# A change to a kernel

A Trainium2 kernel in Tile. Each change is traced through the code before it is run; then its result is given, and at the end why.

## The inputs

From the reference program:

~~~python
D_MODEL = 1024
BATCH = 1
SEQ = 256
DEPTH = 2
GRID_W = 64
CTX_LEN = 256
EPS = 1e-6
N_BRANCH = 3
D_CONV_MIX = D_MODEL
SSD_D_INNER = D_MODEL
SSD_HEADDIM = 64
SSD_HEADS = SSD_D_INNER // SSD_HEADDIM
SSD_GROUPS = 2
SSD_STATE = 128
SSD_CHUNK = 128
XBC_DIM = SSD_D_INNER + 2 * SSD_GROUPS * SSD_STATE
NA_HEADS = 16
NA_HEAD_DIM = 64
NA_WIDTH = NA_HEADS * NA_HEAD_DIM
NA_KH = 8
NA_KW = 16
ROPE_BASE = 10000.0
D_FF = 4 * D_MODEL
IN_SPLITS = (D_CONV_MIX, D_CONV_MIX, D_CONV_MIX, SSD_D_INNER, XBC_DIM, 2 * SSD_HEADS, NA_WIDTH, NA_WIDTH, NA_WIDTH, N_BRANCH * D_MODEL)
IN_COLS = sum(IN_SPLITS)
IN_NAMES = ('conv_b', 'conv_c', 'conv_x', 'ssd_z', 'ssd_xbc', 'ssd_dt', 'na_q', 'na_k', 'na_v', 'gate')
kernel_name = 'hybrid_dit_conv_ssd_na_block'
_first_inputs = setup_inputs
_narrow_inputs = setup_inputs
~~~

The reference program's inputs, by name, type and shape:

~~~text
x: float32 [1, 256, 1024]
c: float32 [1, 1024]
ctx: float32 [1, 256, 1024]
c_ctx: float32 [1024]
w_ada: float32 [2, 1024, 6144]
b_ada: float32 [2, 6144]
norm1_w: float32 [2, 1024]
w_in: float32 [2, 1024, 11808]
conv_mix_w: float32 [2, 3, 1024]
ssd_conv_w: float32 [2, 3, 1536]
ssd_conv_b: float32 [2, 1536]
ssd_a_log: float32 [2, 2, 16]
ssd_dt_bias: float32 [2, 2, 16]
ssd_d: float32 [2, 2, 16]
ssd_norm_w: float32 [2, 1024]
na_rpb: float32 [2, 16, 15, 31]
w_br_conv: float32 [2, 1024, 1024]
w_br_ssd: float32 [2, 1024, 1024]
w_br_na: float32 [2, 1024, 1024]
w_out: float32 [2, 1024, 1024]
norm2_w: float32 [2, 1024]
w_ff1: float32 [2, 1024, 4096]
w_ff2: float32 [2, 4096, 1024]
final_norm_w: float32 [1024]
~~~

## The kernel

This version passes the check below. Parts that the changes do not touch are left out, as marked.

~~~python
import math
from contextlib import ExitStack
import numpy as np
import concourse.bass as bass
import concourse.tile as tile
from concourse import mybir
from concourse.masks import make_identity
F32 = mybir.dt.float32
F32R = mybir.dt.float32r
I32 = mybir.dt.int32
BF16 = mybir.dt.bfloat16
AF = mybir.ActivationFunctionType
ALU = mybir.AluOpType
AX = mybir.AxisListType
PSUM = bass.MemoryType.PSUM
P = 128
DEPTH = 2
D = 1024
KT = D // P
L = 256
CTX = 256
T = L + CTX
H = 16
EPS = 1e-6
FILL = -1.0e30
EB = 3
GRID_W = 64
NA_KH, NA_KW = 8, 16
C_CONVB, C_CONVC, C_CONVX, C_Z, C_XBC, C_DT = 0, 1024, 2048, 3072, 4096, 5632
C_Q, C_K, C_V, C_GATE = 5664, 6688, 7712, 8736
XBC = (8, 9, 0, 1, 2, 3, 4, 5, 6, 7, 10, 11)
NG = 3
FS = 1
FF = 2
AT = ((0, 1, 1), (0, 1, 1))
EACT = (0, 4)
RATE = (0.96, 0.7)
# ... lines 38 to 48 left out
        for _ in range((0, 1, 1, 1, 1, 1, 1, 2)[j]):
# ... lines 50 to 59 left out
ORDER = granule_order()
GIDX = {n: i for i, n in enumerate(ORDER)}
V_BADA, V_N1, V_N2, V_CM, V_SW, V_SB, V_D, V_SN, V_FN, NV = 0, 48, 56, 64, 88, 124, 136, 152, 160, 168
class Fill:
    def __init__(self):
        self.q = []
    def add(self, gen):
        self.q.append(gen)
    def step(self, n=1):
        for _ in range(n):
            while self.q:
                try:
                    next(self.q[0])
                    break
                except StopIteration:
                    self.q.pop(0)
            else:
                return
    def drain(self):
        while self.q:
            self.step()
    def tick(self, rate):
        self.i = getattr(self, "i", 0.0) + rate
        while self.i >= 1.0:
            self.i -= 1.0
            self.step()
def build(tc, xT, cc, crow, vec, dtb, w_ada, w_adt, wg, rpb, rope, tri, out):
    nc = tc.nc
    V, S, G, PE = nc.vector, nc.scalar, nc.gpsimd, nc.tensor
    es = ExitStack()
    mult, add, sub = ALU.mult, ALU.add, ALU.subtract
    def pool(name, bufs=1, **kw):
        return tc.tile_pool(name=name, bufs=bufs, reuse_waits="tile", **kw)
# ... lines 93 to 95 left out
    dp = es.enter_context(tc.tile_pool(name="dp", bufs=1, space=bass.MemoryType.DRAM))
    pm = es.enter_context(tc.tile_pool(name="pm", bufs=4, space=PSUM))
    pq = es.enter_context(tc.tile_pool(name="pq", bufs=4, space=PSUM))
    def act(o, i, f=AF.Copy, **kw):
        return S.activation(o, i, f, **kw)
    def tt(o, a, b, op):
        return V.tensor_tensor(o, a, b, op)
    def stt(o, a, s, b, op0, op1):
        return V.scalar_tensor_tensor(o, a, s, b, op0, op1)
    def bc(ap, n):
        sh = list(ap.shape)
        return ap.unsqueeze(len(sh)).broadcast_to(sh + [n])
    vecs = cp.tile([P, DEPTH, NV], F32, name="vecs")
    nc.scalar.dma_start(vecs, vec)
    cin = cp.tile([P, KT, 2], F32, name="cin")
    nc.sync.dma_start(cin, cc)
    trif = cp.tile([P, 2, P], F32, name="trif")
    nc.gpsimd.dma_start(trif, tri)
    dtbt = cp.tile([P, DEPTH, 64], F32, name="dtbt")
    nc.gpsimd.dma_start(dtbt, dtb)
    ident = cp.tile([P, P], F32, name="ident")
    make_identity(nc, ident)
    ones = cp.tile([P, P], F32, name="ones")
    V.memset(ones, 1.0)
    LE, GE = 0, 1
    gb = cp.tile([P, 1], F32, name="gb")
    RS = 0.5 * math.log(2.0) / 2.0 ** 23
    V.memset(gb, RS * (127.0 - 0.0430) * 2.0 ** 23)
    cw = cp.tile([P, DEPTH, 48], F32, name="cw")
    V.tensor_scalar(cw, vecs[:, :, V_SW:V_SW + 48], 0.5, None, mult)
    dsum = cp.tile([P, DEPTH, 8], F32, name="dsum")
    tt(dsum, vecs[:, :, V_D:V_D + 8], vecs[:, :, V_D + 8:V_D + 16], add)
    def exp_small(pl, tags, o, x):
        sh = list(x.shape)
        k = pl.tile(sh, F32, tag=tags[0], name="ek")
        V.tensor_scalar(k, x, 1.0 / math.log(2.0), 1.5 * 2.0 ** 23, mult, add)
        V.tensor_scalar(k, k, 1.5 * 2.0 ** 23, None, sub)
        r = pl.tile(sh, F32, tag=tags[1], name="er")
        stt(r, k, -0.693359375, x, mult, add)
        stt(r, k, 2.12194440e-4, r, mult, add)
        p = pl.tile(sh, F32, tag=tags[2], name="ep")
        V.tensor_scalar(p, r, 1.0 / 5040, None, mult)
        for n in (720, 120, 24, 6, 2, 1):
            stt(p, p, 1.0 / n, r, add, mult)
        V.tensor_scalar(k, k, 127.0, 2.0 ** 23, add, mult)
        ki = pl.tile(sh, I32, tag=tags[3], name="ei")
        V.tensor_copy(ki, k)
        stt(o, p, 1.0, ki.bitcast(F32), add, mult)
    negA = cp.tile([P, DEPTH, 32], F32, name="negA")
    def neg_a(pl):
        alog = pl.tile([P, DEPTH, 32], F32, tag="nsq", name="alog", bufs=2)
        V.tensor_scalar(alog, dtbt[:, :, 32:64], -87.0, 88.0, ALU.max, ALU.min)
        exp_small(pl, ("ne0", "ne1", "ne2", "ne3"), negA, alog)
        V.tensor_scalar(negA, negA, -1.0, None, mult)
    ct = cp.tile([P, KT, 2], F32, name="ct")
    act(ct, cin, AF.Tanh, scale=0.5)
    ch = cp.tile([P, KT, 2], F32, name="ch")
    V.tensor_scalar(ch, cin, 0.5, None, mult)
    cs = cp.tile([P, KT, 32], F32, name="cs")
    V.memset(cs, 0.0)
    stt(cs[:, :, 0:2], ct, 1.0, ch, add, mult)
    mod = [cp.tile([P, 2, 48], F32, name=f"mod{l}") for l in range(DEPTH)]
    fill = Fill()
    def raw_tile(src):
        r = wp.tile([P, 1024], F32, tag="raw", name="raw", bufs=3)
        nc.sync.dma_start(r, src)
        return r
    def granule(l, name, pl=None):
        r = raw_tile(wg[l, GIDX[name]])
        pl, n = (wp, 2) if pl is None else (pl, NG)
        wh = pl.tile([P, 1024], F32R, tag="wh", name="wh", bufs=n)
        act(wh, r)
        wl = pl.tile([P, 1024], F32R, tag="wl", name="wl", bufs=n)
        tt(wl, r, wh, sub)
        return wh.rearrange("p (k c) -> p k c", k=8), wl.rearrange("p (k c) -> p k c", k=8)
    def products(o, w, src, c0, c1, late_low=False):
        (wh, wl), (xh, xl) = w, src
        terms = [(wh, xh, k) for k in range(8)], [(wh, xl, k) for k in range(8)], [(wl, xh, k) for k in range(8)]
        if late_low:
            terms = terms[0] + terms[2] + terms[1]
        else:
            terms = [t for pair in zip(terms[0], terms[1]) for t in pair] + terms[2]
        for i, (a, b, k) in enumerate(terms):
            PE.matmul(o, a[:, k, :], b[k][:, c0:c1], start=i == 0, stop=i == 23)
    def proj(l, name, src, c0, c1, late_low=False):
        w = granule(l, name)
        ps = pm.tile([P, 512], F32, tag="mm", name="mm")
        o = ps[:, 0:c1 - c0]
        products(o, w, src, c0, c1, late_low)
        return o
    def proj_group(ws, src, segs, use, mid=None):
        for si, seg in enumerate(segs):
            pss = [pm.tile([P, seg[1] - seg[0]], F32, tag="mm", name="mm") for _ in ws]
            (xh, xl), n = src, 0
            for step in range(3):
                for i, w in enumerate(ws):
                    for k in range(8):
                        PE.matmul(pss[i], w[step == 1][:, k, :], (xh, xh, xl)[step][k][:, seg[0]:seg[1]],
                                  start=step == 0 and k == 0, stop=step == 2 and k == 7, skip_group_check=True)
                    if step == 2:
                        use(i, pss[i], seg)
                    if mid is not None:
                        mid(si, step, i)
    def ada(pl):
        ps = pq.tile([P, 512], F32, tag="sm", name="ada")
        for k in range(8):
            for hf in range(2):
                w = pl.tile([P, 1024], F32, tag="ar", name="ar", bufs=12)
# ... lines 204 to 209 left out
        sb = wp.tile([P, 512], F32, tag="ar", name="adas", bufs=2)
        act(sb, ps)
        pt = pq.tile([P, 4, P], F32, tag="sm", name="adat")
        for s in range(4):
            PE.transpose(pt[:, s, :], sb[:, s * P:(s + 1) * P], ident)
        pv = pt.rearrange("p s (b t) -> p s b t", b=4)
        for t in range(2):
            tt(mod[0][:, t, 0:16].rearrange("p (b s) -> p b s", b=4), pv[:, :, :, t].rearrange("p s b -> p b s"),
               vecs[:, 0, V_BADA:V_BADA + 16].rearrange("p (b s) -> p b s", b=4), add)
        yield
    def ada_rows(rows, pl, tag, bufs, jpl, jtag):
        cb = []
        for t in range(2):
            c_ = pl.tile([P, 1024], F32, tag=tag, name="cb", bufs=bufs)
            nc.gpsimd.dma_start(c_, crow[t])
            h_ = wp.tile([P, 1024], F32, tag="ar", name="ch", bufs=2)
            act(h_, c_, AF.Tanh, scale=0.5)
            stt(h_, h_, 1.0, c_, add, mult)
            act(c_, h_, AF.Copy, scale=0.5)
            cb.append(c_)
        yield
        for i in rows:
            l, v = divmod(i + 2, 6)
            nt = 1 if l == 1 and v >= 2 else 2
            acc = cp.tile([P, 2, 8], F32, tag="racc", name="racc")
            for j in range(8):
                w = wp.tile([P, 1024], F32, tag="ar", name="ar", bufs=2)
                nc.sync.dma_start(w, w_adt[i * 8 + j])
                for t in range(nt):
                    o = w if t == nt - 1 else jpl.tile([P, 1024], BF16, tag=jtag, name="aj", bufs=2)
                    V.scalar_tensor_tensor(o, w, 1.0, cb[t], mult, mult, accum_out=acc[:, t, j:j + 1])
                if j == 7:
                    for t in range(nt):
                        tt(mod[l][:, t, v * 8:v * 8 + 8], acc[:, t, :], vecs[:, l, V_BADA + v * 8:V_BADA + v * 8 + 8], add)
                yield
    def run(gen):
        for _ in gen:
            pass
    def rstd_of(pl, acc, n, width):
        m = width // P
        ps = pq.tile([P, m], F32, tag="sm", name="nrm")
        for i in range(m):
            PE.matmul(ps[:, i:i + 1], acc[:, i * P:(i + 1) * P], ones[:, 0:1], start=True, stop=True, skip_group_check=True)
        v = pl.tile([P, m], F32, tag="nv", name="nv")
        V.tensor_scalar(v, ps, 1.0 / n, EPS, mult, add)
        y = pl.tile([P, m], F32, tag="ny", name="ny")
        act(y, v.bitcast(I32), AF.Exp, scale=-RS, bias=gb)
        t = pl.tile([P, m], F32, tag="nt", name="nt")
        for _ in range(2):
            tt(t, v, y, mult)
            stt(t, t, -0.5, y, mult, mult)
            stt(y, t, 1.5, y, add, mult)
        dg = pl.tile([P, m, P], F32, tag="ndg", name="ndg")
        for i in range(m):
            V.tensor_scalar(dg[:, i, :], ident, y[:, i:i + 1], None, mult)
        o = pq.tile([P, width], F32, tag="sm", name="nrb")
        PE.matmul(o, ones, dg.rearrange("p a b -> p (a b)"), start=True, stop=True)
        r = pl.tile([P, width], F32, tag="nr", name="nr")
        act(r, o)
        return r
    def sumsq(pl, acc, h, first):
        if first:
            act(acc, h, AF.Square)
        else:
            s = pl.tile(list(h.shape), F32, tag="nsq", name="nsq", bufs=2)
            act(s, h, AF.Square)
            tt(acc, acc, s, add)
    def norm_acc(pl, t):
        return pl.tile([P, L], F32, tag=f"nacc{t}", name="nacc")
    def norm_stats(pl, tiles, seg):
        acc = norm_acc(pl, seg[2])
        for k in range(8):
            sumsq(pl, acc, tiles[k][:, seg[0]:seg[1]], k == 0)
        return rstd_of(pl, acc, D, L)
    def norm_mod(pl, l, tiles, wv, sc, sh):
        w2 = pl.tile([P, 2, 8], F32, tag="nw", name="nw")
        xh = [xp.tile([P, T], F32R, tag=f"xh{k}", name=f"xh{k}") for k in range(8)]
        xl = [xp.tile([P, T], F32R, tag=f"xl{k}", name=f"xl{k}") for k in range(8)]
        def seg_mod(seg, y):
            c0, c1, t = seg
            stt(w2[:, t, :], mod[l][:, t, sc * 8:sc * 8 + 8], 1.0, vecs[:, l, wv:wv + 8], add, mult)
            t_ = [pl.tile([P, L], F32, tag=f"nt{k}", name="nt") for k in range(8)]
            for k in range(8):
                stt(t_[k], tiles[k][:, c0:c1], w2[:, t, k:k + 1], y, mult, mult)
                act(xh[k][:, c0:c1], t_[k], AF.Identity, bias=mod[l][:, t, sh * 8 + k:sh * 8 + k + 1])
            for k in range(8):
                stt(xl[k][:, c0:c1], t_[k], mod[l][:, t, sh * 8 + k:sh * 8 + k + 1], xh[k][:, c0:c1], add, sub)
        return (xh, xl), seg_mod
    def conv3(o, src, nseq, w0, w1, w2, bias):
        o3 = o.rearrange("p (s t) -> p s t", s=nseq)
        s3 = src.rearrange("p (s t) -> p s t", s=nseq)
        if bias is None:
            act(o, src, AF.Copy, scale=w1)
        else:
            act(o, src, AF.Identity, scale=w1, bias=bias)
        stt(o3[:, :, 1:], s3[:, :, 0:255], w0, o3[:, :, 1:], mult, add)
        stt(o3[:, :, 0:255], s3[:, :, 1:], w2, o3[:, :, 0:255], mult, add)
    def ssd(l, sp, dtr, xs, bcT, full):
        pt = pq.tile([P, 4, P], F32, tag="sm", name="dtt")
        for c in range(4):
            PE.transpose(pt[:, c, :], dtr[:, c * P:(c + 1) * P], ident)
        def small(tag):
            return sp.tile([P, 4, 32], F32, tag=tag, name=tag)
        x = small("dx")
        tt(x, pt[:, :, 0:32], dtbt[:, l, 0:32].unsqueeze(1).broadcast_to([P, 4, 32]), add)
        u = small("du")
        stt(u, x, -1.0, x, mult, ALU.min)
        V.tensor_scalar(u, u, -87.0, None, ALU.max)
        exp_small(sp, ("ds", "dr", "dp", "dz"), u, u)
# ... lines 319 to 327 left out
        for n in (15, 13, 11, 9, 7, 5, 3):
            stt(p, p, 1.0 / n, z, add, mult)
        stt(p, p, 1.0, s, add, mult)
        V.tensor_scalar(p, p, 2.0, None, mult)
        dt = small("dt")
# ... lines 333 to 337 left out
        pa = pq.tile([48, 4, P], F32, tag="sm", name="aT")
# ... lines 339 to 342 left out
        cum = sp.tile([48, 4, P], F32, tag="cum", name="cum")
# ... lines 344 to 348 left out
        off = sp.tile([48, 4, 8], F32, tag="off", name="off")
# ... lines 350 to 361 left out
        cumd = dp.tile([32, 4, P], F32, tag="cumd", name="cumd")
        for d in range(2):
            nc.gpsimd.dma_start(cumd[d * 16:d * 16 + 16], cum[d * 32:d * 32 + 16])
        rest = sp.tile([48, 4, P], F32, tag="E", name="rest", bufs=EB)
        V.memset(rest, 0.0)
        ends = sp.tile([48, 4, 48], F32, tag="ends", name="ends")
# ... lines 368 to 376 left out
        ps = pq.tile([P, 2, 4, 48], F32, tag="sm", name="cumt")
# ... lines 378 to 380 left out
        pe_ = pq.tile([P, 4, 48], F32, tag="sm", name="cume")
        PE.matmul(pe_, ones[0:48, :], ends, start=True, stop=True)
        cumt = sp.tile([P, 4, 32], F32, tag="cumt", name="cumt")
# ... lines 384 to 394 left out
        def behind():
            while late:
                late.pop(0)()
        init = [None, None]
        for seq in (1, 0):
# ... lines 400 to 402 left out
            for c in chunks:
                cols = slice(c * P, (c + 1) * P)
                xt[c] = sp.tile([P, 1024], F32, tag="xt", name="xt", bufs=2)
                for hf in range(2):
                    pt = pq.tile([P, 4, P], F32, tag="sm", name="xtt")
# ... lines 408 to 410 left out
                pt = pq.tile([P, 4, P], F32, tag="sm", name="btt")
                for g in range(2):
                    PE.transpose(pt[:, g, :], bcT[g][:, cols], ident)
                bt[c] = sp.tile([P, 2, P], F32, tag="bt", name="bt", bufs=2)
                act(bt[c], pt[:, 0:2, :])
                if outp:
                    pt = pq.tile([P, 2, P], F32, tag="sm", name="sct")
                    for g in range(2):
                        PE.matmul(pt[:, g, :], bcT[g][:, cols], bcT[2 + g][:, cols], start=True, stop=True)
                    sf[c] = sp.tile([P, 2, 2, P], F32, tag="sf", name="sf", bufs=2)
# ... lines 421 to 424 left out
            for d in range(2):
                order = chunks if d == 0 else chunks[::-1]
                st = init[d]
                for i, c in enumerate(order):
# ... lines 429 to 431 left out
                    xw = sp.tile([P, 1024], F32, tag="xw", name="xw")
                    tt(xw.rearrange("p (h q) -> p h q", h=16), xt[c].rearrange("p (h q) -> p h q", h=16),
                       bc(wS[:, c, d * 16:d * 16 + 16], 64), mult)
                    nst = sp.tile([P, 1024], F32, tag="st", name="st", bufs=4)
# ... lines 436 to 438 left out
                    for g in range(2):
                        ps = pq.tile([P, 512], F32, tag="sm", name="stp")
# ... lines 441 to 451 left out
            for c in chunks:
                cols = slice(c * P, (c + 1) * P)
                dirs = [d for d in range(2) if before[c, d] is not None]
                yo = sp.tile([P, 1024], F32, tag="xw", name="yo")
                for g in range(2):
                    o3 = yo[:, g * 512:g * 512 + 512].rearrange("p (h q) -> p h q", h=8)
                    for n, d in enumerate(dirs):
                        ps = pq.tile([P, 8, 64], F32, tag="sm", name="yop")
# ... lines 460 to 464 left out
                        else:
                            t = sp.tile([P, 8, 64], F32, tag="t1", name="yt")
# ... lines 467 to 469 left out
                for qd in range(4):
                    g = qd // 2
                    hs = [d * 16 + qd * 4 for d in range(2)]
                    t0 = sp.tile([P, 4, P], F32, tag="t0", name="t0", bufs=2)
                    t1 = sp.tile([P, 4, P], F32, tag="t1", name="t1")
                    for d, t in ((0, t0), (1, t1)):
                        E = sp.tile([P, 4, P], F32, tag="E", name="E", bufs=EB)
# ... lines 477 to 489 left out
                    def product(c=c, cols=cols, qd=qd, yo=yo, t0=t0):
                        yp = pq.tile([P, 2, P], F32, tag="sm", name="yp")
# ... lines 492 to 505 left out
    def rope_(ap_, ropet, o, src):
        sh = ap_.tile([P, L], F32, tag="rsh", name="rsh")
        V.stream_shuffle(sh, src, [(i + 16) % 32 for i in range(32)])
        tt(o, src, ropet[:, 0, :], mult)
        tt(sh, sh, ropet[:, 1, :], mult)
        tt(o, o, sh, add)
    def stack_q(ap_, q, w, nb):
        ql = ap_.tile([P, w], F32R, tag="lo", name="ql", bufs=2)
        qs = [ap_.tile([P, w], F32R, tag=f"qs{i}", name="qs", bufs=nb) for i in range(2)]
        for i in range(2):
            own, other = slice(i * 64, i * 64 + 64), slice(64 - i * 64, 128 - i * 64)
            act(qs[i][own], q[own], AF.Copy, scale=0.125)
            stt(ql[own], q[own], 0.125, qs[i][own], mult, sub)
            nc.gpsimd.dma_start(qs[i][other], ql[own])
        return qs
    def stack_k(ap_, k, nb):
        out_ = []
        kh = [ap_.tile([P, T], F32R, tag=f"kh{i}", name="kh", bufs=nb) for i in range(2)]
        kl = [ap_.tile([P, T], F32R, tag=f"kl{i}", name="kl", bufs=nb) for i in range(2)]
        for i in range(2):
            own, other = slice(i * 64, i * 64 + 64), slice(64 - i * 64, 128 - i * 64)
            act(kh[i][own], k[own])
            tt(kl[i][own], k[own], kh[i][own], sub)
            nc.gpsimd.dma_start(kh[i][other], kh[i][own])
            nc.gpsimd.dma_start(kl[i][other], kl[i][own])
        return kh, kl
    pending = []
    def att_tail():
        while pending:
            pending.pop(0)()
    def att_lat(ap_, l, j, qs, ks, vt, bias, yo):
        yp = []
        for hf in range(2):
            PT = []
            for qt in range(2):
                ps = pq.tile([P, T], F32, tag="sm", name="sc")
                for i in range(2):
                    PE.matmul(ps, qs[hf][:, qt * P:(qt + 1) * P], ks[i][hf], start=i == 0, stop=i == 1)
                m = ap_.tile([P, 4], F32, tag="m", name="m", bufs=4)
# ... lines 545 to 547 left out
                pr = ap_.tile([P, T], F32, tag="pr", name="pr", bufs=2)
# ... lines 549 to 552 left out
                def tail(hf=hf, qt=qt, pr=pr, PT=PT):
                    hp, h = slice(hf * 64, hf * 64 + 64), 2 * j + hf
                    if qt == 0:
                        PT.append(ap_.tile([P, 4, L], F32, tag="PT", name="PT", bufs=2))
                    pt = pq.tile([P, 4, P], F32, tag="sm", name="ptt")
# ... lines 558 to 560 left out
                    if qt == 1:
                        if hf == 0:
                            yp.append(pq.tile([P, L], F32, tag="sm", name="pv"))
# ... lines 564 to 570 left out
    def att_ctx(ap_, j, qs, ks, vt, yo):
        yp = []
        for hf in range(2):
            ps = pq.tile([P, 2, CTX], F32, tag="sm", name="scc")
# ... lines 575 to 578 left out
            m = ap_.tile([P, 8], F32, tag="mc", name="mc", bufs=2)
            V.reduce_max(m[:, 0:2], ps, AX.X, negate=True)
            pr = ap_.tile([P, 2, CTX], F32, tag="pr", name="prc", bufs=2)
# ... lines 582 to 586 left out
            def tail(hf=hf, pr=pr):
                hp, h = slice(hf * 64, hf * 64 + 64), 2 * j + hf
                pt = pq.tile([P, 2, CTX], F32, tag="sm", name="ptc")
                for qt in range(2):
                    for kk in range(2):
                        PE.transpose(pt[:, kk, qt * P:(qt + 1) * P], pr[:, qt, kk * P:(kk + 1) * P], ident)
                PT = ap_.tile([P, 2, CTX], F32, tag="PT", name="PTc", bufs=2)
                act(PT, pt)
                if hf == 0:
                    yp.append(pq.tile([P, CTX], F32, tag="sm", name="pvc"))
                for kk in range(2):
                    PE.matmul(yp[0][hp, :], vt[2 + kk][:, h * 64:h * 64 + 64], PT[:, kk, :], start=kk == 0, stop=kk == 1,
                              skip_group_check=True)
                if hf == 1:
                    act(yo[:, L:T], yp[0])
            pending.append(tail)
            yield
    def load_h(hp_, eng, segs):
        h = hp_.tile([P, KT, T], F32, tag="h", name="h")
        for i in segs:
            eng.dma_start(h[:, :, i * L:(i + 1) * L], xT[i])
        return h
    def blocks(h):
        return [h[:, k, :] for k in range(8)]
    BOTH = [(0, L, 0), (L, T, 1)]
    hes, bes = ExitStack(), ExitStack()
    hp_ = hes.enter_context(pool("h0", side="right"))
    bp_ = bes.enter_context(pool("b0", side="right"))
    np_ = bes.enter_context(pool("n0", side="right"))
    h = load_h(hp_, nc.sync, (0,))
    hs = blocks(h)
    def granules(l, names, own=2):
        return [granule(l, n, None if i < own else bp_) for i, n in enumerate(names)]
    FIRST = [("dt", 0)] + [("xbc", j) for j in XBC[:NG - 1]]
    with pool("a0", side="right") as pl:
        g = ada(pl)
        for k in range(8):
            next(g)
            if k == 4:
                stats, acc = {0: norm_stats(np_, hs, BOTH[0])}, None
        ws = granules(0, FIRST)
        run(g)
    nc.sync.dma_start(h[:, :, L:T], xT[1])
    for l in range(DEPTH):
        last = l == DEPTH - 1
        W = L if last else T
        nseq = W // L
        segs = BOTH[:nseq]
        X, seg_mod = norm_mod(np_, l, hs, V_N1, 1, 0)
        seg_mod(BOTH[0], stats[0])
        def context(*at):
            if at == AT[l]:
                seg_mod(BOTH[1], norm_stats(np_, hs, BOTH[1]) if acc is None else rstd_of(np_, acc[1], D, L))
                if l == 0 and ws is not None:
                    neg_a(np_)
        les = ExitStack()
        up = les.enter_context(pool(f"u{l}"))
        yp_ = les.enter_context(pool(f"y{l}"))
        gp_ = les.enter_context(pool(f"g{l}"))
        def utile(w):
            return up.tile([P, w], F32, tag=f"u{w}", name="u", bufs={T: 8 if last else 16, L: 16}[w])
        def ysplit(k, src, scale=None):
            a = yp_.tile([P, W], F32R, tag=f"yh{k}", name="yh")
            b = yp_.tile([P, W], F32R, tag=f"yl{k}", name="yl")
            if scale is None:
                act(a, src)
                tt(b, src, a, sub)
            else:
                act(a, src, AF.Copy, scale=scale)
                stt(b, src, scale, a, mult, sub)
            return a, b
        ses = ExitStack()
        cp_ = ses.enter_context(pool(f"c{l}"))
        def xbc_block(j, ps, pl, seg=None):
            w = W if j >= 10 else T
            if j not in xbc:
                xbc[j] = cp_.tile([P, w], F32, tag=f"bc{j}", name="bc") if j >= 8 else utile(T)
            o = xbc[j]
            if seg is not None:
                w = L
                o = o[:, seg[0]:seg[1]]
            y = np_.tile([P, w], F32, tag=f"nt{j % 8}", name="xy") if seg else pl.tile([P, w], F32, tag="E", name="xy", bufs=EB)
            conv3(y, ps, w // L, cw[:, l, j:j + 1], cw[:, l, 12 + j:13 + j], cw[:, l, 24 + j:25 + j],
                  cw[:, l, 36 + j:37 + j])
            act(o, y, AF.Tanh)
            stt(o, o, 1.0, y, add, mult)
        xbc = {}
        dtr = cp_.tile([P, T], F32, tag="dtr", name="dtr")
        def first(i, ps, seg):
            if i == 0:
                act(dtr[:, seg[0]:seg[1]], ps)
            else:
                xbc_block(XBC[i - 1], ps, None, seg)
# ... lines 680 to 691 left out
        side.add(ssd(l, sp, dtr, xs, [xbc[j] for j in range(8, 12)], not last))
        Y = [], []
        for j in range(8):
            ps = proj(l, ("cc", j), X, 0, W)
            c_ = sp.tile([P, W], F32, tag="E", name="cc", bufs=EB)
# ... lines 697 to 700 left out
            y = sp.tile([P, W], F32, tag="E", name="yc", bufs=EB)
# ... lines 702 to 706 left out
            for part, t in zip(Y, ysplit(j, y)):
                part.append(t)
            side.tick(rate)
            fill.step(1)
        merged = [utile(W) for _ in range(8)]
        def gate(i, j, g=None):
            ps = proj(l, ("gate", i * 8 + j), X, 0, W)
            g = gp_.tile([P, W], F32, tag="gt", name="gt", bufs=2) if g is None else g
            act(g, ps, AF.Tanh, scale=0.5)
            return g
        def gate_br(i, j, Y, g=None):
            g = gate(i, j) if g is None else g
            ps = proj(l, (f"br{i}", j), Y, 0, W)
            if i == 0:
                stt(merged[j], g, 1.0, ps, add, mult)
            else:
                stt(g, g, 1.0, ps, add, mult)
                tt(merged[j], merged[j], g, add)
        for j in range(8):
            gate_br(0, j, Y)
            side.tick(2 * rate)
            fill.step(1)
        side.drain()
        ses.close()
        with pool(f"z{l}") as zp:
            acc = [zp.tile([P, W], F32, tag=f"zacc{g}", name="zacc") for g in range(2)]
            Y = [], []
            for j in range(8):
                ps = proj(l, ("z", j), X, 0, W)
                t = zp.tile([P, W], F32, tag="zt", name="zt", bufs=2)
                act(t, ps, AF.Tanh, scale=0.5)
                stt(t, t, 1.0, ps, add, mult)
                y = xs[j][:, 0:W]
                stt(y, t, 0.5, y, mult, mult)
                g = j // 4
                if j % 4 == 0:
                    act(acc[g], y, AF.Square)
                else:
                    act(t, y, AF.Square)
                    tt(acc[g], acc[g], t, add)
                if j % 4 == 3:
                    r = rstd_of(zp, acc[g], 512, W)
                    for i in range(j - 3, j + 1):
                        yi = xs[i][:, 0:W]
                        stt(yi, yi, vecs[:, l, V_SN + i:V_SN + i + 1], r, mult, mult)
                        for part, p in zip(Y, ysplit(i, yi)):
                            part.append(p)
                fill.step(1)
        aes = ExitStack()
        ap_ = aes.enter_context(pool(f"a{l}"))
        ropet = ap_.tile([P, 2, L], F32, name="ropet")
        nc.gpsimd.dma_start(ropet, rope)
        if not last:
            fill.add(ada_rows(range(3), ap_, "cb", 2, gp_, "gt"))
        vt = [ap_.tile([P, 1024], F32, tag=f"v{t}", name="v") for t in range(4)]
        for qv in range(4):
            pl, tg = ((pm, "mm"), (pq, "sm"))[qv % 2]
            pss = [pl.tile([P, L], F32, tag=tg, name="vps") for _ in range(4)]
            for hf in range(2):
# ... lines 766 to 768 left out
                for t in range(4):
                    o = pss[t]
                    for k4 in range(4):
                        k = hf * 4 + k4
                        ts_ = slice(t * P, (t + 1) * P)
                        PE.matmul(o, X[0][k][:, ts_], wh[:, k4, :], start=k == 0, stop=False)
                        PE.matmul(o, X[0][k][:, ts_], wl[:, k4, :], start=False, stop=False)
                        PE.matmul(o, X[1][k][:, ts_], wh[:, k4, :], start=False, stop=k == 7)
            for t in range(4):
                act(vt[t][:, qv * L:(qv + 1) * L], pss[t])
            fill.step(2)
        yna = []
        att = Fill()
        done = 0
        for j in range(8):
            bias = ap_.tile([P, 2, 384], F32, tag="bias", name="bias", bufs=2)
            nc.gpsimd.dma_start(bias, rpb[l, :, 2 * j:2 * j + 2, :])
            ps = proj(l, ("q", j), X, 0, W)
            q = ap_.tile([P, W], F32, tag="q", name="q")
            rope_(ap_, ropet, q[:, 0:L], ps[:, 0:L])
            if not last:
                act(q[:, L:T], ps[:, L:T])
            att.step(1 if last else 2)
            ps = proj(l, ("k", j), X, 0, T)
            k = ap_.tile([P, T], F32, tag="k", name="k")
            rope_(ap_, ropet, k[:, 0:L], ps[:, 0:L])
            act(k[:, L:T], ps[:, L:T])
            if last:
                att.step(1)
            else:
                att.drain()
            q, k = stack_q(ap_, q, W, 1 + last), stack_k(ap_, k, 1 + last)
            yo = utile(W)
            yna.append(yo)
            att.add(att_lat(ap_, l, j, q, k, vt, bias, yo))
            if not last:
                att.add(att_ctx(ap_, j, q, k, vt, yo))
            for _ in range((0, 1, 1, 1, 1, 1, 1, 2)[j]):
                gate_br(1, done, Y)
                done += 1
                att.step(2)
            fill.step(FS)
        g2 = []
        if last:
            for j in range(8):
                g2.append(gate(2, j, utile(T)[:, 0:W]))
                att.step(1)
        att.drain()
        att_tail()
        Y = [list(t) for t in zip(*[ysplit(k, yna[k]) for k in range(8)])]
        for j in range(8):
            gate_br(2, j, Y, g2[j] if last else None)
            fill.step(1)
        Y = [list(t) for t in zip(*[ysplit(k, merged[k], 0.5) for k in range(8)])]
        fill.drain()
        aes.close()
        if not last:
            hp_ = hes.enter_context(pool("h1", side="right"))
            bp_ = bes.enter_context(pool("b1", side="right"))
            hs = blocks(load_h(hp_, nc.gpsimd, (0, 1)))
        np_ = bes.enter_context(pool(f"n{l + 1}", side="right"))
        def residual(j, ps, v, segs, off=0, acc=None):
            for c0, c1, t in segs:
                stt(hs[j][:, c0:c1], ps[:, c0 - off:c1 - off], mod[l][:, t, v * 8 + j:v * 8 + j + 1], hs[j][:, c0:c1], mult, add)
                if acc is not None:
                    sumsq(np_, acc[t], hs[j][:, c0:c1], j == 0)
        def out_blocks(name, base, Y, v, end):
            group = end and not last
            n = 8 - NG if group else 8
            acc = [norm_acc(np_, t) for _, _, t in segs] if end else None
            for j in range(n):
                residual(j, proj(l, (name, base + j), Y, 0, W), v, segs, 0, acc)
                fill.step(FF)
            y = {}
            if group:
                fill.drain()
                def stats(si, step, i):
                    if si == 1 and step == 0 and i == 1:
                        y[0] = rstd_of(np_, acc[0], D, L)
                proj_group(granules(l, [(name, base + j) for j in range(n, 8)], 0), Y, segs,
                           lambda i, ps, seg: residual(n + i, ps, v, [seg], seg[0], acc), stats)
            elif end:
                y[0] = rstd_of(np_, acc[0], D, L)
            return y, acc
        stats, acc = out_blocks("out", 0, Y, 2, True)
        les.close()
        X, seg_mod = norm_mod(np_, l, hs, V_N2, 4, 3)
        seg_mod(BOTH[0], stats[0])
        with pool(f"f{l}") as fp:
            fh = {}
            def ff1_block(qd, i, ps, c0, c1):
                if i == len(fh[qd][0]):
                    fh[qd][0].append(fp.tile([P, W], F32R, tag=f"fh{i}", name="fh", bufs=2))
                    fh[qd][1].append(fp.tile([P, W], F32R, tag=f"fl{i}", name="fl", bufs=2))
                r = fp.tile([P, c1 - c0], F32, tag="fr", name="fr", bufs=2)
                act(r, ps, AF.Relu)
                t = fp.tile([P, c1 - c0], F32, tag="ft", name="ft", bufs=2)
                tt(t, r, r, mult)
                a = fh[qd][0][i][:, c0:c1]
                act(a, t)
                tt(fh[qd][1][i][:, c0:c1], t, a, sub)
            def ff1(qd, group=False):
                fh[qd] = ([], [])
                n = 0
                if group:
                    n = NG
                    proj_group(granules(l, [("ff1", i) for i in range(NG)]), X, segs,
                               lambda i, ps, seg: ff1_block(qd, i, ps, seg[0], seg[1]), context)
                    fill.add(ada_rows(range(3, 10), bp_, "wl", NG, fp, "fr"))
                for i in range(n, 8):
                    ff1_block(qd, i, proj(l, ("ff1", qd * 8 + i), X, 0, W, late_low=last and qd == 0 and i < 2), 0, W)
                    fill.step(1)
            ff1(0, not last)
            ff1(1)
            for qd in range(4):
                stats, acc = out_blocks("ff2", qd * 8, fh[qd], 5, qd == 3)
                if qd < 2:
                    ff1(qd + 2)
            fill.drain()
    for k in range(8):
        o = np_.tile([P, L], F32, tag=f"nt{k}", name="fo")
        stt(o, hs[k][:, 0:L], vecs[:, 0, V_FN + k:V_FN + k + 1], stats[0], mult, mult)
        nc.sync.dma_start(out[:, k, :], o)
    bes.close()
    hes.close()
    es.close()
def channel_major(v):
    v = np.asarray(v)
    v = v.reshape(v.shape[:-1] + (-1, P))
    return np.moveaxis(v, -1, 0)
def arrange(x, c, ctx, c_ctx, w_ada, b_ada, norm1_w, w_in, conv_mix_w, ssd_conv_w, ssd_conv_b, ssd_a_log, ssd_dt_bias,
            ssd_d, ssd_norm_w, na_rpb, w_br_conv, w_br_ssd, w_br_na, w_out, norm2_w, w_ff1, w_ff2, final_norm_w):
    f = np.float32
    A = np.asarray
    x, c, ctx, c_ctx = A(x), A(c), A(ctx), A(c_ctx)
    xT = np.stack([x[0].T, ctx[0].T]).reshape(2, KT, P, L).transpose(0, 2, 1, 3)
    cc = np.stack([c[0], c_ctx], -1).reshape(KT, P, 2).transpose(1, 0, 2)
    vec = np.zeros((P, DEPTH, NV), f)
    rep = np.repeat(A(ssd_d), 64, axis=-1)
    for l in range(DEPTH):
        cols = [channel_major(v).reshape(P, -1) for v in (
            A(b_ada)[l], A(norm1_w)[l], A(norm2_w)[l], A(conv_mix_w)[l], A(ssd_conv_w)[l], A(ssd_conv_b)[l], rep[l],
            A(ssd_norm_w)[l], A(final_norm_w))]
        vec[:, l, :] = np.concatenate(cols, 1)
    dtb = np.concatenate([A(ssd_dt_bias).reshape(DEPTH, 32), A(ssd_a_log).reshape(DEPTH, 32)], -1)
    dtb = np.broadcast_to(dtb[None], (P, DEPTH, 64))
    w_in = A(w_in)
    wg = np.zeros((DEPTH, len(ORDER), P, 8, P), f)
    start = {"cb": C_CONVB, "cc": C_CONVC, "cx": C_CONVX, "z": C_Z, "xbc": C_XBC, "q": C_Q, "k": C_K, "gate": C_GATE}
    plain = {"br0": A(w_br_conv), "br1": A(w_br_ssd), "br2": A(w_br_na), "out": A(w_out), "ff1": A(w_ff1)}
    ff2 = A(w_ff2)
    for l in range(DEPTH):
        for i, (n, j) in enumerate(ORDER):
            if n == "dt":
                wg[l, i, :, :, 0:32] = w_in[l, :, C_DT:C_DT + 32].reshape(8, P, 32).transpose(1, 0, 2)
            elif n == "v":
                qv, hf = divmod(j, 2)
                b = w_in[l, hf * 512:hf * 512 + 512, C_V + qv * 256:C_V + qv * 256 + 256]
                wg[l, i] = b.reshape(4, P, 256).transpose(1, 0, 2).reshape(P, 8, P)
            else:
                if n == "ff2":
                    q, jj = divmod(j, 8)
                    b = ff2[l, q * 1024:(q + 1) * 1024, jj * P:(jj + 1) * P]
# ... lines 932 to 953 left out
    sgn = np.tile(np.repeat(np.array([-1.0, 1.0], f), 16), 2)
    cos, sin = np.cos(ang).T, np.sin(ang).T * sgn[:, None]
    rope = np.stack([np.tile(m, (2, 1)) for m in (cos, sin)], 1).astype(f)
# ... lines 957 to 963 left out
def kernel(**inputs):
# ... lines 965 to 968 left out
    for name, a in arrange(**inputs).items():
        a = np.ascontiguousarray(a)
        arrays[f"in_{name}_dram"] = a
        args[name] = nc.dram_tensor(f"in_{name}_dram", a.shape, mybir.dt.from_np(a.dtype), kind="ExternalInput").ap()
    args["out"] = nc.dram_tensor("out_0_dram", (P, KT, L), F32, kind="ExternalOutput").ap()
# ... lines 974 to 979 left out
~~~

## The check

Each version is built for the chip and then run in the instruction-level simulator with its race detector on. The run must end, and the outputs must be finite and agree with the reference within bounds. A version can fail by a data race, a semaphore race, a deadlock, NaN or inf, wrong values, a read of memory that it has not written, or a refusal by the build. The simulator fills memory that was never written with NaN and refuses most reads of bytes that still belong to an earlier tile. Tile gives a tile its slot at its first write; tiles of one tag take their slots in the order in which the code first writes them, while other ready work may be reordered; a deadlock over slots is found when the kernel is built. The race detector takes semaphore waits and drains, with what follows from them, as order. Queue order serves between TensorE's matmuls and transposes, except in the row-tile case below; on another engine it does not order a compute instruction's write after an earlier compute instruction's read, whatever the distance. It also counts as data races, when nothing orders them, two engines on one PSUM bank and 32-partition quadrant, reads included; two matmuls from different row tiles of one tiling mode into one bank and quadrant; and two Pool instructions in which different Q7 cores both read or both write the same 16 partitions, the cores being counted from each operand's start partition. A wait on an engine's compute instruction covers its earlier compute instructions. Most reads of SBUF or PSUM bytes last written under another tensor's name are refused, padding included.

## Change 1, to the kernel above

~~~diff
--- before.py
+++ after.py
@@ -143,7 +143,7 @@
         stt(o, p, 1.0, ki.bitcast(F32), add, mult)
     negA = cp.tile([P, DEPTH, 32], F32, name="negA")
     def neg_a(pl):
-        alog = pl.tile([P, DEPTH, 32], F32, tag="nsq", name="alog", bufs=2)
+        alog = pl.tile([P, DEPTH, 32], F32, tag="nsq", name="alog", bufs=3)
         V.tensor_scalar(alog, dtbt[:, :, 32:64], -87.0, 88.0, ALU.max, ALU.min)
         exp_small(pl, ("ne0", "ne1", "ne2", "ne3"), negA, alog)
         V.tensor_scalar(negA, negA, -1.0, None, mult)
@@ -245,52 +245,64 @@
     def run(gen):
         for _ in gen:
             pass
-    def rstd_of(pl, acc, n, width):
+    def rstd_of(pl, parts, n, width):
         m = width // P
         ps = pq.tile([P, m], F32, tag="sm", name="nrm")
         for i in range(m):
-            PE.matmul(ps[:, i:i + 1], acc[:, i * P:(i + 1) * P], ones[:, 0:1], start=True, stop=True, skip_group_check=True)
+            for j, part in enumerate(parts):
+                PE.matmul(ps[:, i:i + 1], part[:, i * P:(i + 1) * P], ones[:, 0:1], start=j == 0, stop=j == len(parts) - 1,
+                          skip_group_check=True)
         v = pl.tile([P, m], F32, tag="nv", name="nv")
         V.tensor_scalar(v, ps, 1.0 / n, EPS, mult, add)
         y = pl.tile([P, m], F32, tag="ny", name="ny")
         act(y, v.bitcast(I32), AF.Exp, scale=-RS, bias=gb)
+        V.tensor_scalar(v, v, -0.5, None, mult)
         t = pl.tile([P, m], F32, tag="nt", name="nt")
         for _ in range(2):
-            tt(t, v, y, mult)
-            stt(t, t, -0.5, y, mult, mult)
-            stt(y, t, 1.5, y, add, mult)
+            for i in range(m):
+                c = slice(i, i + 1)
+                stt(t[:, c], y[:, c], v[:, c], y[:, c], mult, mult)
+            for i in range(m):
+                c = slice(i, i + 1)
+                stt(y[:, c], t[:, c], 1.5, y[:, c], add, mult)
         dg = pl.tile([P, m, P], F32, tag="ndg", name="ndg")
-        for i in range(m):
-            V.tensor_scalar(dg[:, i, :], ident, y[:, i:i + 1], None, mult)
+        tt(dg, ident.unsqueeze(1).broadcast_to([P, m, P]), bc(y, P), mult)
         o = pq.tile([P, width], F32, tag="sm", name="nrb")
         PE.matmul(o, ones, dg.rearrange("p a b -> p (a b)"), start=True, stop=True)
-        r = pl.tile([P, width], F32, tag="nr", name="nr")
-        act(r, o)
-        return r
-    def sumsq(pl, acc, h, first):
-        if first:
-            act(acc, h, AF.Square)
+        return o
+    def sumsq(pl, acc, h, k):
+        if k == 0:
+            act(acc[0], h, AF.Square)
         else:
-            s = pl.tile(list(h.shape), F32, tag="nsq", name="nsq", bufs=2)
+            s = pl.tile(list(h.shape), F32, tag="nsq", name="nsq", bufs=3)
             act(s, h, AF.Square)
-            tt(acc, acc, s, add)
+            if k == 7:
+                acc.append(s)
+            else:
+                tt(acc[0], acc[0], s, add)
     def norm_acc(pl, t):
-        return pl.tile([P, L], F32, tag=f"nacc{t}", name="nacc")
+        return [pl.tile([P, L], F32, tag=f"nacc{t}", name="nacc")]
     def norm_stats(pl, tiles, seg):
         acc = norm_acc(pl, seg[2])
         for k in range(8):
-            sumsq(pl, acc, tiles[k][:, seg[0]:seg[1]], k == 0)
+            sumsq(pl, acc, tiles[k][:, seg[0]:seg[1]], k)
         return rstd_of(pl, acc, D, L)
-    def norm_mod(pl, l, tiles, wv, sc, sh):
-        w2 = pl.tile([P, 2, 8], F32, tag="nw", name="nw")
+    def norm_weight(pl, l, wv, sc):
+        w2 = pl.tile([P, 2, 8], F32, tag="nw", name="nw", bufs=2)
+        for t in range(2):
+            stt(w2[:, t, :], mod[l][:, t, sc * 8:sc * 8 + 8], 1.0, vecs[:, l, wv:wv + 8], add, mult)
+        return w2
+    def norm_mod(pl, l, tiles, w2, sh):
         xh = [xp.tile([P, T], F32R, tag=f"xh{k}", name=f"xh{k}") for k in range(8)]
         xl = [xp.tile([P, T], F32R, tag=f"xl{k}", name=f"xl{k}") for k in range(8)]
-        def seg_mod(seg, y):
+        def seg_mod(seg, y, pre=None):
             c0, c1, t = seg
-            stt(w2[:, t, :], mod[l][:, t, sc * 8:sc * 8 + 8], 1.0, vecs[:, l, wv:wv + 8], add, mult)
-            t_ = [pl.tile([P, L], F32, tag=f"nt{k}", name="nt") for k in range(8)]
+            t_ = pre or [pl.tile([P, L], F32, tag=f"nt{k}", name="nt") for k in range(8)]
             for k in range(8):
-                stt(t_[k], tiles[k][:, c0:c1], w2[:, t, k:k + 1], y, mult, mult)
+                if pre is None:
+                    stt(t_[k], tiles[k][:, c0:c1], w2[:, t, k:k + 1], y, mult, mult)
+                else:
+                    tt(t_[k], t_[k], y, mult)
                 act(xh[k][:, c0:c1], t_[k], AF.Identity, bias=mod[l][:, t, sh * 8 + k:sh * 8 + k + 1])
             for k in range(8):
                 stt(xl[k][:, c0:c1], t_[k], mod[l][:, t, sh * 8 + k:sh * 8 + k + 1], xh[k][:, c0:c1], add, sub)
@@ -623,7 +635,7 @@
         for k in range(8):
             next(g)
             if k == 4:
-                stats, acc = {0: norm_stats(np_, hs, BOTH[0])}, None
+                stats, acc, pre = {0: norm_stats(np_, hs, BOTH[0])}, None, None
         ws = granules(0, FIRST)
         run(g)
     nc.sync.dma_start(h[:, :, L:T], xT[1])
@@ -632,8 +644,9 @@
         W = L if last else T
         nseq = W // L
         segs = BOTH[:nseq]
-        X, seg_mod = norm_mod(np_, l, hs, V_N1, 1, 0)
-        seg_mod(BOTH[0], stats[0])
+        w2 = norm_weight(np_, l, V_N1, 1) if l == 0 else w2
+        X, seg_mod = norm_mod(np_, l, hs, w2, 0)
+        seg_mod(BOTH[0], stats[0], pre)
         def context(*at):
             if at == AT[l]:
                 seg_mod(BOTH[1], norm_stats(np_, hs, BOTH[1]) if acc is None else rstd_of(np_, acc[1], D, L))
@@ -743,9 +756,10 @@
                     act(acc[g], y, AF.Square)
                 else:
                     act(t, y, AF.Square)
-                    tt(acc[g], acc[g], t, add)
+                    if j % 4 < 3:
+                        tt(acc[g], acc[g], t, add)
                 if j % 4 == 3:
-                    r = rstd_of(zp, acc[g], 512, W)
+                    r = rstd_of(zp, [acc[g], t], 512, W)
                     for i in range(j - 3, j + 1):
                         yi = xs[i][:, 0:W]
                         stt(yi, yi, vecs[:, l, V_SN + i:V_SN + i + 1], r, mult, mult)
@@ -827,33 +841,42 @@
             bp_ = bes.enter_context(pool("b1", side="right"))
             hs = blocks(load_h(hp_, nc.gpsimd, (0, 1)))
         np_ = bes.enter_context(pool(f"n{l + 1}", side="right"))
-        def residual(j, ps, v, segs, off=0, acc=None):
+        def residual(j, ps, v, segs, off=0, end=None):
             for c0, c1, t in segs:
                 stt(hs[j][:, c0:c1], ps[:, c0 - off:c1 - off], mod[l][:, t, v * 8 + j:v * 8 + j + 1], hs[j][:, c0:c1], mult, add)
-                if acc is not None:
-                    sumsq(np_, acc[t], hs[j][:, c0:c1], j == 0)
-        def out_blocks(name, base, Y, v, end):
-            group = end and not last
+                if end is not None:
+                    acc, pre, w = end
+                    sumsq(np_, acc[t], hs[j][:, c0:c1], j)
+                    if t == 0:
+                        act(pre[j], hs[j][:, c0:c1], AF.Copy, scale=w[:, j:j + 1])
+        def out_blocks(name, base, Y, v, w=None):
+            group = w is not None and not last
             n = 8 - NG if group else 8
-            acc = [norm_acc(np_, t) for _, _, t in segs] if end else None
+            end = None
+            if w is not None:
+                end = ([norm_acc(np_, t) for _, _, t in segs], [np_.tile([P, L], F32, tag=f"nt{k}", name="nt") for k in range(8)],
+                       w)
             for j in range(n):
-                residual(j, proj(l, (name, base + j), Y, 0, W), v, segs, 0, acc)
+                residual(j, proj(l, (name, base + j), Y, 0, W), v, segs, 0, end)
                 fill.step(FF)
+            if w is None:
+                return
+            acc, pre, _ = end
+            if not group:
+                return {0: rstd_of(np_, acc[0], D, L)}, acc, pre
+            fill.drain()
             y = {}
-            if group:
-                fill.drain()
-                def stats(si, step, i):
-                    if si == 1 and step == 0 and i == 1:
-                        y[0] = rstd_of(np_, acc[0], D, L)
-                proj_group(granules(l, [(name, base + j) for j in range(n, 8)], 0), Y, segs,
-                           lambda i, ps, seg: residual(n + i, ps, v, [seg], seg[0], acc), stats)
-            elif end:
-                y[0] = rstd_of(np_, acc[0], D, L)
-            return y, acc
-        stats, acc = out_blocks("out", 0, Y, 2, True)
+            def stats(si, step, i):
+                if si == 1 and step == 0 and i == 1:
+                    y[0] = rstd_of(np_, acc[0], D, L)
+            proj_group(granules(l, [(name, base + j) for j in range(n, 8)], 0), Y, segs,
+                       lambda i, ps, seg: residual(n + i, ps, v, [seg], seg[0], end), stats)
+            return y, acc, pre
+        w2 = norm_weight(np_, l, V_N2, 4)
+        stats, acc, pre = out_blocks("out", 0, Y, 2, w2[:, 0, :])
         les.close()
-        X, seg_mod = norm_mod(np_, l, hs, V_N2, 4, 3)
-        seg_mod(BOTH[0], stats[0])
+        X, seg_mod = norm_mod(np_, l, hs, w2, 3)
+        seg_mod(BOTH[0], stats[0], pre)
         with pool(f"f{l}") as fp:
             fh = {}
             def ff1_block(qd, i, ps, c0, c1):
@@ -881,14 +904,17 @@
             ff1(0, not last)
             ff1(1)
             for qd in range(4):
-                stats, acc = out_blocks("ff2", qd * 8, fh[qd], 5, qd == 3)
+                if qd < 3:
+                    out_blocks("ff2", qd * 8, fh[qd], 5)
+                else:
+                    w2 = None if last else norm_weight(np_, 1, V_N1, 1)
+                    stats, acc, pre = out_blocks("ff2", 24, fh[qd], 5, vecs[:, 0, V_FN:V_FN + 8] if last else w2[:, 0, :])
                 if qd < 2:
                     ff1(qd + 2)
             fill.drain()
     for k in range(8):
-        o = np_.tile([P, L], F32, tag=f"nt{k}", name="fo")
-        stt(o, hs[k][:, 0:L], vecs[:, 0, V_FN + k:V_FN + k + 1], stats[0], mult, mult)
-        nc.sync.dma_start(out[:, k, :], o)
+        tt(pre[k], pre[k], stats[0], mult)
+        nc.sync.dma_start(out[:, k, :], pre[k])
     bes.close()
     hes.close()
     es.close()
~~~

### Trace

1. Hunks in order.
 - `alog`: tag "nsq", bufs 2 to 3.
 - `rstd_of`: takes a list of parts, accumulates them per column in `ps`, runs Newton per column with pointer scalars, builds `dg` with one `tt`, and returns the PSUM tile `o` (pq "sm") instead of an SBUF copy "nr".
 - `sumsq`: the k == 7 square becomes a second part.
 - `norm_weight`: new, computes `w2` for t = 0 and 1 at once, tag "nw", bufs 2.
 - `norm_mod` takes `w2`; `seg_mod` gains `pre`.
 - The z block passes `[acc[g], t]`.
 - `residual` and `out_blocks`: write `pre[j]` (tags nt0..nt7) on ScalarE for t == 0.
 - The calls at the out and ff2 ends use `norm_weight`; the final loop multiplies `pre[k]` in place and stores it.

2. `rstd_of` matmuls. With two parts and m = 2: column 0 gets start=True then stop=True, then column 1 the same. Does the second start harm column 0? The Trainium skill's PSUM page says `first_mm` clears the bits of the bank, not the data. Column 0 already has both parts, so its sum stays.

3. Newton. `V.tensor_scalar(v, v, -0.5, ...)` follows the ScalarE read of `v.bitcast(I32)`; Tile orders that write after the read. Then t = y·(−0.5v)·y and y = (t + 1.5)·y, the old formula. `v[:, c]` is a [P,1] fp32 SBUF scalar starting at partition 0, like the tensors. `dg[p,i,q] = ident[p,q]·y[p,i]` has shape [P, m, P] on both inputs, both in SBUF from quadrant 0. Legal and equal to the old loop.

4. The returned PSUM tile. Width is 256 or 512 fp32, at most 2 KiB, one bank. Consumers: `stt(t_[k], tiles..., w2..., y)`, `tt(t_[k], t_[k], y)`, `stt(yi, yi, vecs..., r)` and the final `tt(pre[k], pre[k], stats[0])`: VectorE with one PSUM tensor input each, legal. Can holding it starve the four "sm" slots? At the start: ada's `ps`, `nrm`, `nrb`, then `adat` make four, and `ada`'s own `ps` is freed by `act(sb, ps)`. `nrb` is read by `seg_mod` after `adat` supplies mod[0]; no fifth tile is needed first. In `out_blocks`, `stats` makes `nrb` during segment 1, and the remaining matmuls there use pm. In z, nothing from pq is opened between `r` and its four readers. No cycle.

5. Tag "nsq" at three slots. At l = 0 with n = 5, blocks 0..4 allocate two squares each except the first; then segment 0 gives j = 5, 6, 7 and keeps one `s` in acc[0]. Segment 1's step 0 reads it through `rstd_of`; j = 7 of segment 1 keeps another for `context`. At most two retained while one circulates. In `context`, `neg_a`'s `alog` comes after `rstd_of` has consumed its part. Closes. In z, `t` with j % 4 == 3 is retained only until its matmuls, with the next "zt" in the other slot.

6. `pre`. Eight tiles nt0..nt7, each first written by `act(pre[j], ..., scale=w[:, j:j+1])`. At l = 0, j = 0..4 come in the first loop and 5..7 in segment 0. `seg_mod` then scales them in place and later context tiles of the same tags wait for their release. For the last layer w is `vecs[:, 0, V_FN:V_FN + 8]`, giving h·w, and the final `tt` multiplies by stats[0]. Values match the old `stt`.

7. `norm_weight` for l = 0, V_N1, sc = 1 reads `mod[0][:, t, 8:16]` for both t. `ada` writes `mod[0][:, t, 0:16]` for t in range(2). Written.

8. l = 0, V_N2, sc = 4 reads `mod[0][:, t, 32:40]`. `ada_rows(range(3), ...)`: i = 2 gives divmod(4, 6) = (0, 4), nt = 2, so both t are written; `fill.drain()` before `aes.close()` finishes the rows. Written.

9. ff2 end of l = 0, `norm_weight(np_, 1, V_N1, 1)` reads `mod[1][:, t, 8:16]`. Row i = 5 gives (1, 1), nt = 2. It ends at the 25th step of the second generator (1 + 3·8). Steps before qd == 3: 5 + 8 + 16 already make 29 by the end of qd 0. Written.

10. l = 1, `w2 = norm_weight(np_, l, V_N2, 4)` reads `mod[1][:, 0, 32:40]` and `mod[1][:, 1, 32:40]`. Row i = 8 gives divmod(10, 6) = (1, 4). Here `nt = 1 if l == 1 and v >= 2 else 2` gives 1, and `for t in range(nt): tt(mod[l][:, t, v * 8:v * 8 + 8], ...)` writes t = 0 only. Who writes t = 1? `mod` is a bare `cp.tile([P, 2, 48], ...)` with no memset; `ada` touches mod[0] alone as printed; no other printed line writes mod. So the second trip, t = 1, reads eight columns never written. The old code computed `w2[:, t, :]` inside `seg_mod(seg, y)`, and at l = 1 the second norm is called only with BOTH[0], so t = 1 was never read.

11. Is that read avoided because its result is unused? `w2[:, 1, :]` has no later reader at l = 1 (only `w2[:, 0, :]` goes to `out_blocks`, and `pre` replaces the stt). But the `stt` is still issued and reads the bytes; nothing printed removes it. The outputs would remain right, yet the read itself is certain on every schedule.

12. Remaining places: SBUF in the n pools gains one 1 KiB "nsq" slot and a 64-byte "nw" slot and loses the 1 KiB "nr"; small. Lines 680 to 691, where pools may be closed, are left out; no verdict rests on them.

13. Weighing: arithmetic, slots and PSUM use close. The one fault is step 10, certain at l = 1 before the out projection. The never-written bytes hold NaN, so a report as NaN on the way is the neighbouring possibility, but the cause is a read of unwritten memory. The forecast is failure by that read.

Verdict before the run: it reads memory that it has not written, or goes out of bounds (chance of passing: 5 in 100).

### Result

The version read memory that it had not written, or went out of bounds.

~~~text
RuntimeError: Attempt to read data for sbuf tensor mod1_102 (id: 20) accessed memory that's uninitialized
~~~

## Trying a fix

Step 10 found this fault: the message's mod1 is `mod[1]`, whose columns 32 to 39 for t = 1 row i = 8 never writes, yet `norm_weight` reads them. The suffix 102 and id 20 are labels. The repair must limit that call to t = 0.

~~~diff
--- before.py
+++ after.py
@@ -290,5 +290,5 @@
     def norm_weight(pl, l, wv, sc):
         w2 = pl.tile([P, 2, 8], F32, tag="nw", name="nw", bufs=2)
-        for t in range(2):
+        for t in range(1 if l == 1 and sc >= 2 else 2):
             stt(w2[:, t, :], mod[l][:, t, sc * 8:sc * 8 + 8], 1.0, vecs[:, l, wv:wv + 8], add, mult)
         return w2
~~~

The new bound mirrors `nt` in `ada_rows`, so only the call with l = 1 and sc = 4 drops t = 1. Its one reader takes `w2[:, 0, :]`, and the calls with sc = 1 keep both halves for `context`. No tile or slot is added. The remaining risk is a race or value fault later in the run, in the retained squares, the PSUM result or `pre`; steps 2 to 6 find none. Chance of passing: 87 in 100.

The patched version passed the check.

The run confirms that the patch cures the fault: at l = 1 the second norm no longer issues the t = 1 read, and the outputs pass (the patched version was not run on a chip). It adds no order and gives up nothing that the change set out to do, since the dropped half had no use. The two calls with sc = 1 and the call with l = 0 and sc = 4 read written columns, so no other printed call needs mending.

## Why change 1 failed

The rule comes from the check: no VectorE instruction may read SBUF memory that was never written, whether or not its result is used. Before the change `seg_mod` computed the weight per segment, and the second norm of the last layer runs only with `BOTH[0]`.

By the code only the checker objects: at l = 1 nothing reads `w2[:, 1, :]` of the second norm. A chip would compute an unused value (not run).

The trace in hindsight. The forecast was right, by the right cause. Step 10 decided it, and step 11 rightly kept the dead read as a fault.

Recounted: in step 9 the second generator writes row (1, 1) at step 1 + 3·8 = 25, against 5 + 8 + 16 = 29 steps by the end of qd 0. In step 8 the row is (0, 4) with nt = 2.

Step 12 leaves lines 680 to 691 open without using them, and step 10 limits `ada` to what is printed. The pass of the patched version settles, for the simulator, the doubts on slots, PSUM operands and `pre` in steps 4 to 6.

To carry over. When a computation per segment is hoisted into a loop over all segments, check for every layer that each slice of its source is written, including slices whose result goes unused; here the producer's `nt` skipped one.
